# A change to a kernel

A Trainium2 kernel in Tile for eight cores. Each change is traced through the code before it is run; then its result is given, and at the end why.

## The inputs

From the reference program:

~~~python
D_MODEL = 1024
BATCH = 1
SEQ = 512
DEPTH = 2
CHUNK = 64
Q_BLOCK = 128
HEAD_DIM = 64
FOX_HEADS = 4
SB_HEADS = 4
SWA_HEADS = 8
SWA_KV_HEADS = 1
SWA_GROUP = SWA_HEADS // SWA_KV_HEADS
SWA_WINDOW = 128
WINDOW_CHUNKS = SWA_WINDOW // CHUNK
D_MIX = (FOX_HEADS + SB_HEADS + SWA_HEADS) * HEAD_DIM
FOX_W = FOX_HEADS * HEAD_DIM
SB_W = SB_HEADS * HEAD_DIM
SWA_W = SWA_HEADS * HEAD_DIM
SWA_KV_W = SWA_KV_HEADS * HEAD_DIM
IN_SPLITS = (FOX_W, FOX_W, FOX_W, FOX_HEADS, SB_W, SB_W, SB_W, SWA_W, SWA_KV_W, SWA_KV_W)
IN_COLS = sum(IN_SPLITS)
D_FF = 4 * D_MODEL
NUM_BUCKETS = 32
MAX_DISTANCE = 128
EPS = 1e-6
kernel_name = "hymba_style_fox_stickbreak_swa_sink_block"
_drawn_inputs = setup_float32
def setup_float32(seed: int = 0) -> dict:
    key = jax.random.key(0)
    ks = jax.random.split(key, 16)
    f32 = jnp.float32
    def gain(k, shape):
        return 1.0 + 0.02 * jax.random.normal(k, shape, f32)
    return {
        "x": jax.random.normal(ks[0], (BATCH, SEQ, D_MODEL), f32),
        "attn_norm_g": gain(ks[1], (DEPTH, D_MODEL)),
        "w_in": jax.random.normal(ks[2], (DEPTH, D_MODEL, IN_COLS), f32) * D_MODEL ** -0.5,
        "b_forget": jax.random.uniform(ks[3], (DEPTH, FOX_HEADS), f32, minval=1.0, maxval=4.0),
        "fox_q_norm_g": gain(ks[4], (DEPTH, HEAD_DIM)),
        "fox_k_norm_g": gain(ks[5], (DEPTH, HEAD_DIM)),
        "swa_q_norm_g": gain(ks[6], (DEPTH, HEAD_DIM)),
        "swa_k_norm_g": gain(ks[7], (DEPTH, HEAD_DIM)),
        "swa_sinks": 0.5 * jax.random.normal(ks[8], (DEPTH, SWA_HEADS), f32),
        "rel_bias": 0.5 * jax.random.normal(ks[9], (NUM_BUCKETS, SWA_HEADS), f32),
        "group_norm_g": gain(ks[10], (DEPTH, D_MIX)),
        "w_out": jax.random.normal(ks[11], (DEPTH, D_MIX, D_MODEL), f32) * D_MIX ** -0.5,
        "mlp_norm_g": gain(ks[12], (DEPTH, D_MODEL)),
        "w_up": jax.random.normal(ks[13], (DEPTH, D_MODEL, D_FF), f32) * D_MODEL ** -0.5,
        "w_down": jax.random.normal(ks[14], (DEPTH, D_FF, D_MODEL), f32) * D_FF ** -0.5,
    }
def setup_float32(seed=0):
    import zlib
    import numpy as np
    out = dict(_drawn_inputs(seed))
    spreads = {}
    factors = {'fox_q_norm_g': 8.0,
     'fox_k_norm_g': 7.959,
     'swa_q_norm_g': 5.359,
     'swa_k_norm_g': 5.168,
     'swa_sinks': 64.0,
     'group_norm_g': 3.053,
     'mlp_norm_g': 2.999}
    for name, (base, spread) in spreads.items():
        noise = np.random.default_rng([zlib.crc32(name.encode()), seed]).standard_normal(out[name].shape)
        drawn = base * np.exp(spread * noise) if base else spread * noise
        out[name] = jnp.asarray(drawn.astype(out[name].dtype))
    for name, factor in factors.items():
        out[name] = (out[name] * factor).astype(out[name].dtype)
    return out
def setup_inputs():
    return {k: jnp.asarray(v).astype(jnp.bfloat16) for k, v in setup_float32(0).items()}
~~~

## The kernel

This version passes the check below. Parts that the changes do not touch are left out, as marked.

~~~python
import math
import numpy as np
import ml_dtypes
import concourse.bass as bass
from concourse import mybir
AF = mybir.ActivationFunctionType
ALU = mybir.AluOpType
AX = mybir.AxisListType
BF = mybir.dt.bfloat16
HF = mybir.dt.float16
F32 = mybir.dt.float32
GROUPS = [list(range(8))]
# ... lines 13 to 59 left out
    cf[:, :, 0] = 1.0
    cf[1, :64, 0] = 0.0
    cf[:, :, 1] = 1.0 - cf[:, :, 0]
    return big, offs, cf, oneh
def kernel(tc, ins, outs):
    nc = tc.nc
    pid = nc.partition_id()
    is_sb = pid >= 4
    out = outs[0]
    big, offs, cf_np, oneh_np = _consts()
    cbig_d = nc.inline_tensor(big, name="cbig")
    cf_d = nc.inline_tensor(cf_np, name="cf")
    oneh_d = nc.inline_tensor(oneh_np, name="oneh")
    tab_d = nc.dram_tensor("tab", [8, 192], BF, kind="Internal")
    def bc(ap, shape):
        return ap.to_broadcast(shape)
    with (
# ... lines 77 to 89 stand in the diff
            if len(shape) == 3:
                return a.rearrange("p (a b) -> p a b", a=shape[1])
            return a.rearrange("p (a b c) -> p a b c", a=shape[1], b=shape[2])
        mm = nc.tensor.matmul
# ... lines 94 to 101 stand in the diff
        cfm = sb.tile([128, 2], F32, name="cfm")
        oneh = sb.tile([32, 192], BF, name="oneh_s")
        xo = sb.tile([64, 1024], BF, name="xo")
        rel = sb.tile([32, 8], BF, name="rel")
        G = sb.tile([16, 128], BF, name="grow")
        G1 = sb.tile([32, 128], BF, name="grow1")
        G2 = sb.tile([4, 128], BF, name="grow2")
        sk = sb.tile([128, 2, 2], BF, name="sk")
        W = [sb.tile([128, 8, 385], BF, name=f"w_in{l}") for l in range(L)]
        WO = [sb.tile([128, 8, 1024], BF, name=f"w_o{l}") for l in range(L)]
        WU = [sb.tile([128, 8, 512], BF, name=f"w_u{l}") for l in range(L)]
        WD = [sb.tile([128, 4, 1024], BF, name=f"w_d{l}") for l in range(L)]
        base = pid * 64 + is_sb * 516
        hd4 = pid % 4
        def load_w_in(l):
            src = ins["w_in"][l]
            r = []
# ... lines 119 to 125 left out
        with tc.manual_schedule(engines={mybir.EngineType.PE, mybir.EngineType.SP, mybir.EngineType.DVE, mybir.EngineType.Activation}):
# ... lines 127 to 166 left out
            identity = sb.tile([128, 128], BF, name="identity")
# ... lines 168 to 178 left out
            wt = sb.tile([128, 512], BF, name="wt")
            nc.vector.memset(wt[:], 0.0)
            onesf = sb.tile([64, 128], F32, name="onesf")
            nc.vector.memset(onesf[:], 1.0)
            def mean_sq(x, pS):
                xsq = wk.tile([128, 8, 64], BF, name="xsq")
                act(xsq[:], x[:], AF.Square)
                for c in range(8):
                    mm(pS[:, 0:64], cst("mean"), xsq[:, c, :], start=(c == 0), stop=(c == 7), skip_group_check=True)
                mean_col(pS, xsq)
            def mean_col(pS, xsq):
                for c in range(8):
                    for h in range(2):
                        mm(pS[64 * h:64 * h + 64, 64:65], xsq[:, c, :], cst("mean")[:, 0:1], start=(c == 0), stop=(c == 7), skip_group_check=True)
            def row_scale(pS, name):
                ln = sb.tile([128, 64], F32, name="ln" + name)
                act(ln[:], pS[:, 0:64], AF.Ln, bias=epsc)
                al = sb.tile([128, 64], F32, name="al" + name)
                act(al[:], ln[:], AF.Exp, scale=-0.5)
                nc.vector.tensor_scalar(al[:], al[:], 1.0, None, ALU.min)
                return ln, al
            def row_col(pS, name):
                c = sb.tile([128, 1], F32, name="ac" + name)
                act(c[:], pS, AF.Ln, bias=epsc)
                act(c[:], c[:], AF.Exp, scale=-1.0)
                nc.vector.tensor_scalar(c[:], c[:], 1.0, None, ALU.min)
                return c
            def scaled_ms(pS, al2, name):
                so = sb.tile([128, 1], F32, name="so" + name)
                stt(so[:], pS, EPS, al2[:], ALU.add, ALU.mult)
                return so
            def send_rows(dst, x, c0, c1, gidx, al):
                for c in range(c0, c1):
                    stt(dst[:, c, :], x[:, c, :], gcol[:, gidx + c:gidx + c + 1], al[:], ALU.mult, ALU.mult)
            xres = sb.tile([128, 8, 64], F32, name="xres")
            gcol = sb.tile([128, 48], F32, name="gcol")
            sqx = wk.tile([64, 1024], BF, name="sqx")
            ms0 = sb.tile([128, 1], F32, name="ms0")
            msh = sb.tile([64, 2], F32, name="msh")
            act(sqx[:, 0:512], xo[:, 0:512], AF.Square, scale=1.0 / 32, accum_out=msh[:, 0:1])
# ... lines 219 to 235 stand in the diff
            warm(2)
            l0 = sb.tile([128, 1], F32, name="l0")
            act(l0[0:64, :], ms0[0:64, :], AF.Ln, bias=epsc[0:64, :])
            a0 = sb.tile([128, 1], F32, name="a0")
# ... lines 240 to 246 stand in the diff
                    mm(pxs[:, 64 * c:64 * c + 64], xsc[:, 128 * c:128 * c + 128], ident[0:64, 0:64], start=True, stop=True, skip_group_check=True)
            warm(7)
            hX = big8("hX", [128, 8, 8, 64])
            sX = sb.tile([128, 8], F32, name="sX")
            xgX = sb.tile([128, 8, 64], HF, name="xgX")
            with tc.collective(replica_groups=GROUPS, shared_outs=[hX, sX[:]], sems=5) as cc:
                for p in range(4):
                    s = slice(2 * p, 2 * p + 2)
                    tt(xgX[:, s, :], pxs[:, 128 * p:128 * p + 128].rearrange("p (c f) -> p c f", c=2), bc(gcol[:, s].unsqueeze(2), [128, 2, 64]), ALU.mult)
                    inc = cc.remote_dma_broadcast_einops(hX[:, s], xgX[:, s, :], remote_sem=cc.sems[p], repeat="R p c f -> S p c R f")
                    cc.wait_inc(cc.sems[p], inc, acquire=[hX[:, s]])
                al2x = row_col(ms0[:, 0:1], "x")
                so = scaled_ms(ms0[:, 0:1], al2x, "x")
                inc = cc.remote_dma_broadcast_einops(sX[:].unsqueeze(2), so[:], remote_sem=cc.sems[4], repeat="R p f -> S p R f")
                cc.wait_inc(cc.sems[4], inc, acquire=[sX[:]])
# ... lines 262 to 268 stand in the diff
            warm(3)
            nc.sync.dma_start(out=tab_d[:, :], in_=tab_s[:])
            load_small()
            def toep_ap(start, np_, nf):
                a = tab_d[bass.ds(pid, 1), start:start + nf]
                return bass.AP(a.tensor, a.offset, [[1, np_], [1, nf]])
            nc.sync.dma_start(out=BR[0:64, :], in_=toep_ap(0, 64, 128))
            nc.sync.dma_start(out=BR[64:128, 0:64], in_=toep_ap(64, 64, 64))
            nc.sync.dma_start(out=BR[64:128, 64:128], in_=toep_ap(0, 64, 64))
            nc.sync.dma_start(out=cb[:], in_=cbig_d[:, :])
            load_gains()
            late = load_wo(0) + load_mlp(0) + load_w_in(1)
            RT = sb.tile([128, 4, 386], HF, name="RT")
            RW = RT[:, :, 0:384].rearrange("p j (g d) -> p j g d", g=6)
            VE = sb.tile([128, 4, 64], HF, name="VE")
            nc.gpsimd.memset(VE[:], 0.0)
            def in_proj(l, hT, pj, piece):
                for j in range(4):
# ... lines 287 to 296 stand in the diff
            nc.vector.tensor_copy(gA[:], pg[:, 0:2])
            tt(gB[:], gA[:], pg[:, 2:4], ALU.mult)
            nc.vector.tensor_scalar(gA[:], gB[:], cfm[:, 0:1], cfm[:, 1:2], ALU.mult, ALU.add)
            nc.vector.tensor_scalar(gA[:], gA[:], 0.125, None, ALU.mult)
            for p in range(2, 4):
                in_proj(0, hT, pj, (2 * p, 2 * p + 2))
            skf = sb.tile([128, 2, 2], F32, name="skf")
            act(skf[:], sk[:], AF.Copy)
        def row_stats(l, sgat):
            sc = wk.tile([128, 4], F32, name="sc")
            rs = wk.tile([128, 4], F32, name="rs")
            for h in range(2):
                r = slice(64 * h, 64 * h + 64)
                nc.gpsimd.tensor_scalar(sc[r], sgat[r, h::2], EPS, None, ALU.mult)
                act(rs[r], sgat[r, h::2], AF.Ln)
            act(rs[:], rs[:], AF.Exp, scale=-0.5)
            return sc, rs
        def normed(l, pj, sc, rs, QT, KT, norm, gate, gin):
# ... lines 315 to 318 left out
            def squares(j):
                act(sq[:, j, :], pj[j][:, 0:256], AF.Square, scale=0.125)
# ... lines 321 to 323 left out
            def values(j):
                act(RT[:, j, 256:384], pj[j][:, 256:384], AF.Copy, scale=rs[:, j:j + 1])
# ... lines 326 to 335 left out
            def apply(j):
                tt(RW[:, j, 0:4, :], pj[j][:, 0:256].rearrange("p (g d) -> p g d", g=4), bc(T[:, j, 0:4].unsqueeze(2), [128, 4, 64]), ALU.mult)
            def turn(j, pk, pq):
                for i, pt in enumerate((pq, pk)):
                    mm(pt[:, 128 * (j % 2):128 * (j % 2) + 128], RW[:, j, 2 * i:2 * i + 2, :], ident, start=(j % 2 == 0), stop=True, skip_group_check=True)
            def key(j, pt):
                act(KT[:, 128 * j:128 * j + 256], pt[:, 0:256], AF.Copy)
            def query(j, pt):
                nc.vector.tensor_scalar(QT[:, 128 * j:128 * j + 256], pt[:, 0:256], gA[:, l:l + 1], None, ALU.mult)
            zr = pz.tile([128, 512], F32, name="zr")
            warm(9, zr)
# ... lines 347 to 351 left out
            gin(1)
            scale_arg(0)
            scale_ln(0)
            gin(2)
            scale_exp(0)
            sums(2)
            gin(3)
            sums(3)
            gate[0]()
            values(3)
            scale_arg(2)
            scale_ln(2)
            gate[1]()
            scale_exp(2)
            apply(0)
            gate[2]()
# ... lines 368 to 381 stand in the diff
            apply(3)
            gate[7](q0)
            warm(2, zr)
            turn(3, k2, q2)
            warm(1, zr)
            mm(zr[:], anti, bc(BR[:].unsqueeze(1), [128, 4, 128]), start=True, stop=False, skip_group_check=True)
            mm(zr[:, 0:128], anti, NT[:], start=False, stop=False, skip_group_check=True)
            gate[5]()
            query(0, q0)
            key(2, k2)
            query(2, q2)
            gate[8]()
            gate[6]()
            nc.gpsimd.tensor_copy(VE[0:64, :, :], RW[0:64, :, 4, :])
            nc.gpsimd.tensor_copy(VE[64:128, 1:4, :], RW[64:128, 0:3, 4, :])
            return zr
        def swa_logits(zr, QT, KT):
            for c in range(8):
                j, o = c // 2, c % 2
                q = QT[64:128, 64 * c:64 * c + 64]
                if o:
                    mm(zr[64:128, 128 * j:128 * j + 128], q, KT[64:128, 64 * c - 64:64 * c + 64], start=False, stop=True, skip_group_check=True)
                else:
                    mm(zr[0:64, 128 * j:128 * j + 64], q, KT[64:128, 64 * c:64 * c + 64], start=False, stop=True, skip_group_check=True)
                    if c:
                        mm(zr[0:64, 128 * j + 64:128 * j + 128], q, KT[64:128, 64 * c - 64:64 * c], start=False, stop=True, skip_group_check=True)
        def swa_max(l, zr):
            mx = wk.tile([128, 4], F32, name="mx")
            nc.vector.tensor_reduce(mx[:], zr[:].rearrange("p (j k) -> p j k", j=4), AX.X, ALU.max)
            nm = wk.tile([128, 4], F32, name="nm")
            nc.vector.tensor_scalar(nm[:], mx[:], skf[:, 0, l:l + 1], -1.0, ALU.max, ALU.mult)
            return nm
        def swa_exp(l, zr, nm):
            es = wk.tile([128, 4], F32, name="es")
            act(es[:], nm[:], AF.Exp, bias=skf[:, 0, l:l + 1])
            P = wk.tile([128, 512], HF, name="Ps")
            sm = wk.tile([128, 4], F32, name="sms")
            for j in range(4):
                act(P[:, 128 * j:128 * j + 128], zr[:, 128 * j:128 * j + 128], AF.Exp, bias=nm[:, j:j + 1], accum_out=sm[:, j:j + 1])
            return P, sm, es
        def swa_diag(sm, es):
            tt(sm[:], sm[:], es[:], ALU.add)
            nc.vector.reciprocal(sm[:], sm[:])
            r = []
            for j in range(4):
                dg = wk.tile([128, 128], HF, name=f"dgs{j}")
                nc.vector.tensor_scalar(dg[:], ident, sm[:, j:j + 1], None, ALU.mult)
# ... lines 429 to 435 stand in the diff
            return pt, PT
        def swa_out(PT, po):
            for c in range(8):
                j = c // 2
# ... lines 440 to 447 stand in the diff
            nch = wk.tile([128, 2, 4], BF, name="nch")
            rows = wk.tile([2, 512], BF, name="rows")
            f1 = wk.tile([128, 4], F32, name="f1")
            f2 = wk.tile([128, 4], F32, name="f2")
            nlf = wk.tile([128, 4], F32, name="nlf")
            nh = wk.tile([128, 2, 4], BF, name="nh")
            def gate(j):
                act(f1[:, j:j + 1], pj[j][:, 384:385], AF.Identity, scale=rs[:, j:j + 1], bias=skf[:, 1, l:l + 1])
            def gate0():
                nc.vector.tensor_scalar(f2[:], f1[:], -1.0, 30.0, ALU.mult, ALU.min)
            def gate1():
                act(f2[:], f2[:], AF.Exp)
            def gate2():
                act(f2[:], f2[:], AF.Ln, bias=1.0)
            def gate3():
                stt(nlf[:], f1[:], -1.0, f2[:], ALU.mult, ALU.max)
                nc.vector.tensor_copy(nh[:, 0, :], nlf[:])
                tt(nh[:, 1, :], nlf[:], nh[:, 0, :], ALU.subtract)
            pcr = []
            def gate4(pt):
                pc = pt[:, 256:260]
                mm(pc, cpre, nh[:, 0, :], start=False, stop=False, skip_group_check=True)
                mm(pc, cpre, nh[:, 1, :], start=False, stop=False, skip_group_check=True)
                for i in range(3):
                    for h in range(2):
                        mm(pc[:, i + 1:4], ones, bc(nh[:, h, i:i + 1], [128, 3 - i]), start=False, stop=(i == 2 and h == 1), skip_group_check=True)
            def gate7(pt):
                pc = pt[:, 256:260]
# ... lines 476 to 482 stand in the diff
            def gate6():
                act(rows[:], pcr[0][0:2, :], AF.Copy)
# ... lines 485 to 491 stand in the diff
                return z
            def logits(j, z):
                n = 128 * (j + 1)
                mm(z[:, 0:n], QT[0:64, 128 * j:n], KT[0:64, 0:n], start=False, stop=False, skip_group_check=True)
                mm(z[:, 0:n], ones[0:2, :], rows[:, 0:n], start=False, stop=True, skip_group_check=True)
                return z
            def top(j, z):
                nc.vector.tensor_reduce(nmf[:, j:j + 1], z[:, 0:128 * (j + 1)], AX.X, ALU.max, negate=True)
            def soft(j, z):
                n = 128 * (j + 1)
                P = wk.tile([128, 512], HF, name=f"Pf{j}")
                act(P[:, 0:n], z[:, 0:n], AF.Exp, bias=nmf[:, j:j + 1], accum_out=smf[:, j:j + 1])
                return P
            def diag(j):
                nc.vector.reciprocal(smf[:, j:j + 1], smf[:, j:j + 1])
                dg = wk.tile([128, 128], HF, name=f"dgf{j}")
# ... lines 508 to 514 stand in the diff
            def out_of(j, PT):
                for i in range(j + 1):
                    mm(po[j // 2][0:64, 128 * (j % 2):128 * (j % 2) + 128], RW[:, i, 5, :], PT[:, 128 * i:128 * i + 128], start=(i == 0), stop=(i == j), skip_group_check=True)
            zs = []
            def masks():
                zs.extend(zmask(j) for j in (3, 2))
            zr = normed(l, pj, sc, rs, QT, KT, (0, 1, 2, 3), (gate0, gate1, gate2, gate3, gate4, gate5, gate6, gate7, masks), gate)
            swa_logits(zr, QT, KT)
            z3, z2 = zs
            logits(3, z3)
            nm = swa_max(l, zr)
            logits(2, z2)
# ... lines 527 to 574 stand in the diff
                return z
            def clip(j, z):
                n = 128 * (j + 1)
                a = wk.tile([128, n], F32, name=f"az{j}")
                nc.vector.tensor_scalar(a[:, 0:n], z[:, 0:n], 30.0, None, ALU.min)
                return a
            def e(j, a):
                act(a[:, 0:128 * (j + 1)], a[:, 0:128 * (j + 1)], AF.Exp)
            def ln1(j, a):
                act(a[:, 0:128 * (j + 1)], a[:, 0:128 * (j + 1)], AF.Ln, bias=1.0)
            def soft2(j, z, a):
                n = 128 * (j + 1)
                lt = wk.tile([128, 512], HF, name=f"Pf{j}")
                stt(lt[:, 0:n], z[:, 0:n], 60000.0, a[:, 0:n], ALU.min, ALU.max)
                return lt
            def sums(j, z, ls):
                for i in range(j + 1):
                    lt = ls[:, 128 * i:128 * i + 128]
                    mm(z[:, 128 * i:128 * i + 128], cst("ntri"), lt, start=False, stop=(i == j), skip_group_check=True)
                    if i:
                        mm(z[:, 0:128 * i], cst("nones"), bc(lt.unsqueeze(1), [128, i, 128]), start=False, stop=(i == j), skip_group_check=True)
# ... lines 596 to 600 left out
            def out_of(j, p):
                for i in range(j + 1):
                    mm(po[j // 2][0:64, 128 * (j % 2):128 * (j % 2) + 128], RW[:, i, 5, :], p[:, 128 * i:128 * i + 128], start=(i == 0), stop=(i == j), skip_group_check=True)
            zr = normed(l, pj, sc, rs, QT, KT, (1, 3), [lambda *_: None] * 9, lambda j: None)
            z3 = logits(3)
            z2 = logits(2)
            swa_logits(zr, QT, KT)
            z1 = logits(1)
            z01.append(z1)
            z0 = logits(0)
            a3 = clip(3, z3)
            a2 = clip(2, z2)
            e(3, a3)
            nm = swa_max(l, zr)
            e(2, a2)
            ln1(3, a3)
            ln1(2, a2)
            l3 = soft2(3, z3, a3)
            a1 = clip(1, z1)
            a0 = clip(0, z0)
            sums(3, z3, l3)
            l2 = soft2(2, z2, a2)
            e(1, a1)
            sums(2, z2, l2)
            e(0, a0)
            ln1(1, a1)
            ln1(0, a0)
# ... lines 628 to 642 stand in the diff
            w0 = weights(0, z0)
            swa_out(PTS, po)
            out_of(2, w2)
# ... lines 646 to 651 stand in the diff
        al2c = al2x
        sgat = sX
        for l in range(L):
            if l:
                late = load_wo(1) + load_mlp(1)
                after(late, last_d)
            QT = sb.tile([128, 512], HF, name=f"QT{l}")
            KT = sb.tile([128, 512], HF, name=f"KT{l}")
            msg = sb.tile([128, 512], HF, name=f"msg{l}")
            sc, rs = row_stats(l, sgat)
            ordered = {mybir.EngineType.PE, mybir.EngineType.DVE, mybir.EngineType.Activation}
            with tc.If(pid < 4) as cmp:
                with tc.manual_schedule(engines=ordered):
                    fox(l, pj, sc, rs, QT, KT, msg)
            with cmp.Else():
                with tc.manual_schedule(engines=ordered):
                    stick(l, pj, sc, rs, QT, KT, msg)
            with tc.manual_schedule(engines={mybir.EngineType.PE}):
                oR = sb.tile([128, 8, 64], HF, name=f"oR{l}")
                with tc.collective(replica_groups=GROUPS, shared_outs=[oR[:]], sems=1) as cc:
                    inc = cc.remote_dma_broadcast_einops(
                        oR[:], msg[:].rearrange("p (s f) -> p s f", s=8), remote_sem=cc.sems[0], rearrange="R p S f -> S p R f")
                    cc.wait_inc(cc.sems[0], inc, acquire=[oR[:]])
                sq = wk.tile([128, 8, 64], BF, name="sqo")
                tt(sq[:, 0:4], oR[:, 0:4], oR[:, 0:4], ALU.mult)
# ... lines 677 to 683 stand in the diff
                    mm(pgn[:, 0:64], cst("mswa"), sq[:, 4 + i, :], start=False, stop=False, skip_group_check=True)
                    mm(pgn[:, 64:128], cst("mswa"), sq[:, i, :], start=False, stop=(i == 3), skip_group_check=True)
                warm(6)
                Tl = wk.tile([128, 2, 64], F32, name="Tl")
                Tg = wk.tile([128, 2, 64], HF, name="Tg")
                act(Tl[:].rearrange("p a f -> p (a f)"), pgn[:, 0:128], AF.Ln, bias=epsc)
                act(Tg[:], Tl[:], AF.Exp, scale=-0.5)
                mix = wk.tile([128, 2, 4, 64], HF, name="mix")
                tt(mix[:], og[:].rearrange("p (a r) f -> p a r f", a=2), bc(Tg[:].unsqueeze(2), [128, 2, 4, 64]), ALU.mult)
                mixf = mix[:].rearrange("p a r f -> p (a r) f")
                xm = sb.tile([128, 8, 64], F32, name=f"xm{l}")
                xg = sb.tile([128, 8, 64], HF, name=f"xg{l}")
# ... lines 696 to 702 stand in the diff
                                mm(px[:, 64 * (c - c0):64 * (c - c0) + 64], WO[l][:, R, 128 * c:128 * c + 128], mixf[:, R, :],
                                   start=(R == 0), stop=(R == 7), skip_group_check=True)
                        s = slice(c0, c1)
                        tt(xm[:, s, :], px[:, 0:64 * n].rearrange("p (c f) -> p c f", c=n), xcur[:, s, :], ALU.add)
# ... lines 707 to 722 stand in the diff
                            for h in range(2):
                                act(xmr[:, 512 * h:512 * h + 512], px[h][0:64, :], AF.Copy)
                U = []
                for f in range(4):
                    for k in range(4, 8):
                        mm(pU[f][:], WU[l][:, k, 128 * f:128 * f + 128], hM[:, k], start=False, stop=(k == 7))
                    u = wk.tile([128, 512], HF, name=f"u{f}")
                    act(u[:], pU[f][:], AF.Relu, scale=1.0 / 16)
                    tt(u[:], u[:], u[:], ALU.mult)
                    U.append(u)
                lnm, aln = row_scale(pSm, f"m{l}")
                r2 = sb.tile([128, 64], F32, name=f"r2{l}")
                act(r2[:], lnm[:], AF.Exp, scale=-1.0)
                a2 = sb.tile([128, 64], F32, name=f"a2{l}")
                stt(a2[:], al[:], 256.0, al[:], ALU.mult, ALU.mult)
                ia = sb.tile([128, 64], F32, name=f"ia{l}")
                nc.vector.reciprocal(ia[:], a2[:])
                stt(r2[:], ia[:], 65536.0, r2[:], ALU.mult, ALU.mult)
                al = aln
                alc = al2c
                al2 = row_col(pSm[:, 64:65], f"m{l}")
                D = big8(f"D{l}", [128, 8, 8, 64])
                DR = big8(f"DR{l}", [128, 8, 8, 64])
                xn = sb.tile([128, 8, 64], F32, name=f"xn{l}")
                last = l == L - 1
                if not last:
                    hN = big8(f"hN{l}", [128, 8, 8, 64])
                    sG = sb.tile([128, 8], F32, name=f"sG{l}")
                    xgn = sb.tile([128, 8, 64], HF, name=f"xgn{l}")
                    shared = [DR, hN, sG[:]]
                    nsem = 11
                else:
                    r2c = sb.tile([64, 1], F32, name="r2c")
                    yrow = sb.tile([64, 1024], BF, name="yrow")
                    yp = [bigp.tile([128, 4096], BF, tag="big8", name=f"yall{p}")[0:64, :].rearrange("p (a b c) -> p a b c", a=2, b=8) for p in range(2)]
                    yall = [yp[0][:, 0], yp[0][:, 1], yp[1][:, 0], yp[1][:, 1, :, 0:128], yp[1][:, 1, :, 128:256]]
                    shared = [DR] + yp
                    nsem = 10
                xs = wk.tile([128, 8, 64], BF, name="xs")
# ... lines 762 to 768 stand in the diff
                                    mm(pD[c - c0][:], WD[l][:, f, 128 * c:128 * c + 128], U[f][:], start=(f == 0), stop=(f == 3))
                                if fs[-1] == 3:
                                    act(D[:, c].rearrange("p s f -> p (s f)"), pD[c - c0][:], AF.Copy)
# ... lines 772 to 782 stand in the diff
                                    mm(pR[:, 128 * (c - c0):128 * (c - c0) + 128], DR[:, c, R:R + 2, :], ident, start=(R == 0 and c == c0), stop=(R == 6), skip_group_check=True)
                            ys = slice(128 * c0, 128 * c1)
                            yt = wk.tile([64, 256], F32, name="yt")
                            stt(yt[:, 0:128 * n], pR[64:128, 0:128 * n], r2c[:, 0:1], xmr[:, ys], ALU.mult, ALU.add)
                            stt(yrow[:, ys], pR[0:64, 0:128 * n], r2c[:, 0:1], yt[:, 0:128 * n], ALU.mult, ALU.add)
                            inc = cc.remote_dma_broadcast_einops(yall[p], yrow[:, ys], remote_sem=cc.sems[5 + p], repeat="R p f -> S p R f")
                            cc.wait_inc(cc.sems[5 + p], inc, acquire=[yall[p]])
                            return
                        for R in range(8):
                            mm(pR[:, 0:64 * n], ident, DR[:, s, R, :], start=(R == 0), stop=(R == 7))
                        t = wk.tile([128, 2, 64], F32, name="t")
                        tt(t[:, 0:n], pR[:, 0:64 * n].rearrange("p (c f) -> p c f", c=n), bc(r2[:].unsqueeze(1), [128, n, 64]), ALU.mult)
                        tt(xn[:, s, :], t[:, 0:n], xm[:, s, :], ALU.add)
                        send_rows(xgn, xn, c0, c1, 8, al)
                        inc = cc.remote_dma_broadcast_einops(hN[:, s], xgn[:, s, :], remote_sem=cc.sems[5 + p], repeat="R p c f -> S p c R f")
                        cc.wait_inc(cc.sems[5 + p], inc, acquire=[hN[:, s]])
                        act(xs[:, s, :], xn[:, s, :], AF.Square)
                    if last:
                        stt(r2c[:], pSm[0:64, 64:65], EPS, alc[0:64, :], ALU.add, ALU.mult)
                        nc.vector.reciprocal(r2c[:], r2c[:])
                        nc.vector.tensor_scalar(r2c[:], r2c[:], 256.0, None, ALU.mult)
                    down(0)
                    down(1)
                    down(2)
                    total(0)
                    down(3)
                    down(4)
                    total(1)
                    if last:
                        total(2)
                        total(3)
# ... lines 814 to 827 stand in the diff
                        so = scaled_ms(pS2[:, 64:65], al2, "n")
                        last_d = nc.vector.tensor_copy(gB[:, 0:1], so[:])
                        inc = cc.remote_dma_broadcast_einops(sG[:].unsqueeze(2), so[:], remote_sem=cc.sems[10], repeat="R p f -> S p R f")
                        cc.wait_inc(cc.sems[10], inc, acquire=[sG[:]])
                        in_proj(1, hT, pj, PIECES[3])
                        in_proj(1, hT, pj, PIECES[4])
            if not last:
                xcur = xn
                _, al = row_scale(pS2, "n")
                al2c = row_col(pS2[:, 64:65], "n")
                sgat = sG
            else:
                for p in range(4):
                    nc.sync.dma_start(
                        out=out[0, :, 256 * p:256 * p + 256].rearrange("(r p) d -> p r d", p=64), in_=yp[p // 2][:, p % 2])
~~~

## The check

Each version is built for the chip and then run in the instruction-level simulator with its race detector on. The run must end, and the outputs must be finite and agree with the reference within bounds. A version can fail by a data race, a semaphore race, a deadlock, NaN or inf, wrong values, a read of memory that it has not written, or a refusal by the build. The simulator fills memory that was never written with NaN and refuses most reads of bytes that still belong to an earlier tile. Tile gives a tile its slot at its first write; tiles of one tag take their slots in the order in which the code first writes them, while other ready work may be reordered; a deadlock over slots is found when the kernel is built. The race detector takes semaphore waits and drains, with what follows from them, as order. Queue order serves between TensorE's matmuls and transposes, except in the row-tile case below; on another engine it does not order a compute instruction's write after an earlier compute instruction's read, whatever the distance. It also counts as data races, when nothing orders them, two engines on one PSUM bank and 32-partition quadrant, reads included; two matmuls from different row tiles of one tiling mode into one bank and quadrant; and two Pool instructions in which different Q7 cores both read or both write the same 16 partitions, the cores being counted from each operand's start partition. A wait on an engine's compute instruction covers its earlier compute instructions. Most reads of SBUF or PSUM bytes last written under another tensor's name are refused, padding included.

## Change 1, to the kernel above

~~~diff
--- before.py
+++ after.py
@@ -77,13 +77,13 @@
         tc.sbuf_pool(name="sb", bufs=1) as sb,
         tc.sbuf_pool(name="wk", bufs=1) as wk,
         tc.sbuf_pool(name="bigp", bufs=4) as bigp,
-        tc.psum_pool(name="ps", bufs=7) as pp,
+        tc.psum_pool(name="ps", bufs=1) as pp,
         tc.psum_pool(name="pz", bufs=1) as pz,
     ):
         nc.scalar.preload_act_table_set("natural_log_exp_and_others")
-        def ps(name, dt=F32):
+        def ps(name, b, dt=F32):
             n = 512 if dt == F32 else 1024
-            return pp.tile([128, n], dt, tag="b", name=name)
+            return pp.tile([128, n], dt, tag=f"b{b}", name=name)
         def big8(name, shape):
             t = bigp.tile([128, 4096], HF, tag="big8", name=name)
             a = t[0:shape[0], :]
@@ -94,8 +94,8 @@
         act = nc.scalar.activation
         tt = nc.vector.tensor_tensor
         stt = nc.vector.scalar_tensor_tensor
-        def warm(n, pool=None):
-            t = ps("warm") if pool is None else pool if pool is not pz else pz.tile([128, 512], F32, name="zr")
+        def warm(n, t=None):
+            t = pz.tile([128, 512], F32, name="zr") if t is None else t
             for _ in range(n):
                 mm(t[:], wt[:, 0:128], wt[:], start=True, stop=True, skip_group_check=True)
         cb = sb.tile([128, big.shape[1]], BF, name="cb")
@@ -219,17 +219,17 @@
             nc.vector.tensor_tensor_reduce(sqx[:, 512:1024], xo[:, 512:1024], xo[:, 512:1024], 1.0 / 1024, 0.0, ALU.mult, ALU.add, msh[:, 1:2])
             for h in range(2):
                 tt(ms0[64 * h:64 * h + 64, :], msh[:, 0:1], msh[:, 1:2], ALU.add)
-            pgx = ps("pg", BF)
+            pgx = ps("pg", 0, BF)
             nc.tensor.transpose(pgx[:, 0:16], G[0:16, :], ident[0:16, 0:16])
             nc.vector.tensor_copy(gcol[:, 0:16], pgx[:, 0:16])
-            px = ps("pxo", BF)
+            px = ps("pxo", 1, BF)
             for c in range(8):
                 nc.tensor.transpose(px[:, 64 * c:64 * c + 64], xo[:, 128 * c:128 * c + 128], ident[0:64, 0:64])
             BR = sb.tile([128, 128], BF, name="BR")
             NT = sb.tile([128, 128], BF, name="NT")
             nc.gpsimd.memset(NT[:], 0.0)
             nc.gpsimd.memset(NT[64:128, 64:128], NEG)
-            pt = ps("ptab")
+            pt = ps("ptab", 2)
             mm(pt[0:8, 0:192], rel[:, :], oneh[:, :], start=True, stop=True)
             tab_s = sb.tile([8, 192], BF, name="tab_s")
             nc.vector.tensor_copy(tab_s[:], pt[0:8, 0:192])
@@ -240,7 +240,7 @@
             act(a0[0:64, :], l0[0:64, :], AF.Exp, scale=-0.5)
             nc.vector.tensor_scalar(a0[0:64, :], a0[0:64, :], 1.0, None, ALU.min)
             xsc = sb.tile([64, 1024], HF, name="xsc")
-            pxs = ps("pxs")
+            pxs = ps("pxs", 4)
             for p in range(4):
                 nc.vector.tensor_scalar(xsc[:, 256 * p:256 * p + 256], xo[:, 256 * p:256 * p + 256], a0[0:64, 0:1], None, ALU.mult)
                 for c in (2 * p, 2 * p + 1):
@@ -262,7 +262,7 @@
             act(xres[:].rearrange("p c f -> p (c f)"), px[:, 0:512], AF.Copy)
             dga = sb.tile([64, 64], F32, name="dga")
             nc.vector.tensor_scalar(dga[:], ident[0:64, 0:64], a0[0:64, 0:1], None, ALU.mult)
-            pa = ps("pa")
+            pa = ps("pa", 5)
             mm(pa[:, 0:64], onesf[:], dga[:], start=True, stop=True)
             al = sb.tile([128, 64], F32, name="alx")
             nc.vector.tensor_copy(al[:], pa[:, 0:64])
@@ -287,10 +287,10 @@
                     for k in range(*piece):
                         mm(pj[j][:, 0:385], hT[:, k, 128 * j:128 * j + 128], W[l][:, k, :], start=(k == 0), stop=(k == 7))
             hT = hX.rearrange("p c r f -> p c (r f)")
-            pj = [ps(f"pj{j}") for j in range(4)]
+            pj = [ps(f"pj{j}", j) for j in range(4)]
             for p in range(2):
                 in_proj(0, hT, pj, (2 * p, 2 * p + 2))
-            pg = ps("pg2", BF)
+            pg = ps("pg2", 6, BF)
             nc.tensor.transpose(pg[:, 0:4], G2[:, :], ident[0:4, 0:4])
             gA = sb.tile([128, 2], F32, name="gA")
             gB = sb.tile([128, 2], F32, name="gB")
@@ -368,14 +368,14 @@
             apply(1)
             values(0)
             values(2)
-            k0, q0 = ps("pk0"), ps("pq0")
+            k0, q0 = ps("pk0", 4), ps("pq0", 5)
             turn(0, k0, q0)
             gate[3]()
             turn(1, k0, q0)
             warm(1, zr)
             apply(2)
             gate[4](q0)
-            k2, q2 = ps("pk2"), ps("pq2")
+            k2, q2 = ps("pk2", 6), ps("pq2", 0)
             turn(2, k2, q2)
             key(0, k0)
             values(1)
@@ -429,7 +429,7 @@
                 r.append(dg)
             return r
         def swa_flip(P, dgs):
-            pt = ps("pts")
+            pt = ps("pts", 5)
             for j in range(4):
                 mm(pt[:, 128 * j:128 * j + 128], P[:, 128 * j:128 * j + 128], dgs[j][:], start=True, stop=True, skip_group_check=True)
             PT = wk.tile([128, 512], HF, name="PTs")
@@ -440,8 +440,8 @@
                 o = po[c // 4][64:128, 64 * (c % 4):64 * (c % 4) + 64]
                 p = PT[:, 64 * c:64 * c + 64]
                 mm(o, RW[:, j, 4, :] if c % 2 else VE[:, j, :], p, start=True, stop=True, skip_group_check=True)
-        def gains():
-            pg = ps("pg3", BF)
+        def gains(b):
+            pg = ps("pg3", b, BF)
             nc.tensor.transpose(pg[:, 0:32], G1[:, :], ident[0:32, 0:32])
             nc.vector.tensor_copy(gcol[:, 16:48], pg[:, 0:32])
         def fox(l, pj, sc, rs, QT, KT, msg):
@@ -476,7 +476,7 @@
                 nc.vector.tensor_copy(nch[:, 0, :], pc)
                 tt(nch[:, 1, :], pc, nch[:, 0, :], ALU.subtract)
             def gate5():
-                pr = ps("pr")
+                pr = ps("pr", 1)
                 for i in range(4):
                     mm(pr[0:2, 128 * i:128 * i + 128], nch[:, :, i], ident, start=True, stop=True, skip_group_check=True)
                 pcr.append(pr)
@@ -485,7 +485,7 @@
             nmf, smf = wk.tile([128, 4], F32, name="nmf"), wk.tile([128, 4], F32, name="smf")
             z01 = []
             def zmask(j):
-                z = ps("zrow") if j else z01[0][:, 256:384]
+                z = ps("zrow", 5 - j if j > 1 else 4) if j else z01[0][:, 256:384]
                 if j == 1:
                     z01.append(z)
                 mm(z[:, 128 * j:128 * j + 128], ident, cst("masku"), start=bool(j), stop=False, skip_group_check=True)
@@ -508,7 +508,7 @@
                 nc.vector.tensor_scalar(dg[:], ident, smf[:, j:j + 1], None, ALU.mult)
                 return dg
             def flip(j, P, dg):
-                pt = ps("ptf")
+                pt = ps("ptf", {3: 6, 2: 0, 1: 1}[j]) if j else pt2[:, 384:512]
                 for i in range(j + 1):
                     mm(pt[:, 128 * i:128 * i + 128], P[:, 128 * i:128 * i + 128], dg[:], start=True, stop=True, skip_group_check=True)
                 return pt, wk.tile([128, 512], HF, name=f"PT{j}")
@@ -527,48 +527,47 @@
             z1, z0 = zmask(1), zmask(0)
             logits(1, z1)
             logits(0, z0)
-            warm(3)
             top(3, z3)
             Ps, sm, es = swa_exp(l, zr, nm)
             top(2, z2)
             top(1, z1)
             top(0, z0)
             P3 = soft(3, z3)
+            P2 = soft(2, z2)
+            P1 = soft(1, z1)
+            P0 = soft(0, z0)
+            warm(3)
             dgs = swa_diag(sm, es)
             ptS, PTS = swa_flip(Ps, dgs)
-            P2 = soft(2, z2)
             d3 = diag(3)
             pt3, PT3 = flip(3, P3, d3)
-            warm(4)
+            d2 = diag(2)
+            pt2, PT2 = flip(2, P2, d2)
+            d1 = diag(1)
+            d0 = diag(0)
+            po = [ps("po0", 2), ps("po1", 3)]
             act(PTS[:], ptS[:], AF.Copy)
-            P1 = soft(1, z1)
-            d2 = diag(2)
-            po = [ps("po0"), ps("po1")]
+            nc.vector.tensor_copy(PT3[:], pt3[:])
+            pt1, PT1 = flip(1, P1, d1)
+            pt0, PT0 = flip(0, P0, d0)
             swa_out(PTS, po)
-            pt2, PT2 = flip(2, P2, d2)
-            nc.vector.tensor_copy(PT3[:], pt3[:])
-            P0 = soft(0, z0)
-            d1 = diag(1)
-            pt1, PT1 = flip(1, P1, d1)
+            act(PT2[:, 0:384], pt2[:, 0:384], AF.Copy)
+            act(PT0[:, 0:128], pt0[:, 0:128], AF.Copy)
             out_of(3, PT3)
-            act(PT2[:, 0:384], pt2[:, 0:384], AF.Copy)
-            d0 = diag(0)
-            pt0, PT0 = flip(0, P0, d0)
+            nc.vector.tensor_copy(PT1[:, 0:256], pt1[:, 0:256])
             out_of(2, PT2)
-            nc.vector.tensor_copy(PT1[:, 0:256], pt1[:, 0:256])
-            act(PT0[:, 0:128], pt0[:, 0:128], AF.Copy)
             nc.vector.tensor_copy(msg[:, 256:512], po[1][:, 0:256])
             out_of(1, PT1)
             out_of(0, PT0)
             if l == 0:
-                gains()
+                gains(4)
             act(msg[:, 0:256], po[0][:, 0:256], AF.Copy)
             warm(8)
         def stick(l, pj, sc, rs, QT, KT, msg):
             z01 = []
             def logits(j):
                 n = 128 * (j + 1)
-                z = ps("zT") if j else z01[0][:, 256:384]
+                z = ps("zT", 5 - j if j > 1 else 4) if j else z01[0][:, 256:384]
                 for i in range(j + 1):
                     mm(z[:, 128 * i:128 * i + 128], KT[0:64, 128 * i:128 * i + 128], QT[0:64, 128 * j:n], start=(i == 0 and j > 0), stop=False, skip_group_check=True)
                 mm(z[:, 128 * j:n], ident, cst("masks"), start=False, stop=True, skip_group_check=True)
@@ -628,15 +627,13 @@
             Ps, sm, es = swa_exp(l, zr, nm)
             l1 = soft2(1, z1, a1)
             l0 = soft2(0, z0, a0)
-            if l == 0:
-                gains()
             sums(1, z1, l1)
             sums(0, z0, l0)
             w3 = weights(3, z3)
             dgs = swa_diag(sm, es)
             ptS, PTS = swa_flip(Ps, dgs)
             w2 = weights(2, z2)
-            po = [ps("po0"), ps("po1")]
+            po = [ps("po0", 6), ps("po1", 0)]
             out_of(3, w3)
             act(PTS[:], ptS[:], AF.Copy)
             w1 = weights(1, z1)
@@ -646,6 +643,8 @@
             nc.vector.tensor_copy(msg[:, 256:512], po[1][:, 0:256])
             out_of(1, w1)
             out_of(0, w0)
+            if l == 0:
+                gains(1)
             act(msg[:, 0:256], po[0][:, 0:256], AF.Copy)
             warm(8)
         xcur = xres
@@ -677,7 +676,7 @@
                 act(sq[:, 4:8], oR[:, 4:8], AF.Square)
                 og = wk.tile([128, 8, 64], HF, name="og")
                 nc.gpsimd.tensor_tensor(og[:], oR[:], bc(gcol[:, 16 + 16 + 8 * l:16 + 24 + 8 * l].unsqueeze(2), [128, 8, 64]), ALU.mult)
-                pgn = ps("pgn")
+                pgn = ps("pgn", 5)
                 for i in range(4):
                     mm(pgn[:, 0:128], cst("mfull"), sq[:, i::4, :], start=(i == 0), stop=False, skip_group_check=True)
                 for i in range(4):
@@ -696,7 +695,7 @@
                 hM = big8(f"hM{l}", [128, 8, 8, 64])
                 with tc.collective(replica_groups=GROUPS, shared_outs=[hM], sems=5) as cc:
                     for p, (c0, c1) in enumerate(((0, 1), (1, 2), (2, 4), (4, 6), (6, 8))):
-                        px = ps("px")
+                        px = ps("px", (1, 4, 6, 0, 2)[p])
                         n = c1 - c0
                         for c in range(c0, c1):
                             for R in range(8):
@@ -707,16 +706,16 @@
                         send_rows(xg, xm, c0, c1, 16 + 8 * l, al)
                         inc = cc.remote_dma_broadcast_einops(hM[:, s], xg[:, s, :], remote_sem=cc.sems[p], repeat="R p c f -> S p c R f")
                         cc.wait_inc(cc.sems[p], inc, acquire=[hM[:, s]])
-                warm(6, pz)
-                pU = [ps(f"pU{f}") for f in range(4)]
-                pSm = ps("pS")
+                warm(6)
+                pU = [ps(f"pU{f}", (3, 5, 1, 4)[f]) for f in range(4)]
+                pSm = ps("pS", 6)
                 for k in range(4):
                     for f in range(4):
                         mm(pU[f][:], WU[l][:, k, 128 * f:128 * f + 128], hM[:, k], start=(k == 0), stop=False)
                     if k == 3:
                         mean_sq(xm, pSm)
                         if l == L - 1:
-                            px = [ps("pxr") for _ in range(2)]
+                            px = [ps("pxr", b) for b in (0, 2)]
                             for c in range(8):
                                 nc.tensor.transpose(px[c // 4][0:64, 128 * (c % 4):128 * (c % 4) + 128], xm[:, c, :], identf)
                             xmr = sb.tile([64, 1024], F32, name="xmr")
@@ -762,7 +761,7 @@
                 with tc.collective(replica_groups=GROUPS, shared_outs=shared, sems=nsem) as cc:
                     def down(p):
                         c0, c1 = PIECES[p]
-                        pD = [ps("pD") for c in range(c0, c1)]
+                        pD = [ps("pD", (0, 2, 3, 5, 1, 4, 0, 2)[c]) for c in range(c0, c1)]
                         for fs in ((0, 1, 2), (3,)) if p == 0 else ((0, 1, 2, 3),):
                             for c in range(c0, c1):
                                 for f in fs:
@@ -772,11 +771,11 @@
                         s = slice(c0, c1)
                         inc = cc.remote_dma_broadcast_einops(DR[:, s], D[:, s], remote_sem=cc.sems[p], rearrange="R p c S f -> S p c R f")
                         cc.wait_inc(cc.sems[p], inc, acquire=[DR[:, s]])
-                    def total(p, pR=None):
+                    def total(p):
                         c0, c1 = PIECES[p]
                         n = c1 - c0
                         s = slice(c0, c1)
-                        pR = pR or ps("pR")
+                        pR = ps("pR", (6, 6, 5, 4, 6)[p])
                         if last:
                             for c in range(c0, c1):
                                 for R in range(0, 8, 2):
@@ -814,14 +813,14 @@
                         total(4)
                     else:
                         hT = hN.rearrange("p c r f -> p c (r f)")
-                        pR2, pR3, pS2 = ps("pR2"), ps("pR3"), ps("pS2")
-                        pj = [ps(f"pj{j}") for j in range(4)]
-                        total(2, pR2)
+                        pj = [ps(f"pj{j}", j) for j in range(4)]
+                        total(2)
                         in_proj(1, hT, pj, PIECES[0])
-                        total(3, pR3)
-                        total(4, pR2)
+                        total(3)
+                        total(4)
                         in_proj(1, hT, pj, PIECES[1])
                         in_proj(1, hT, pj, PIECES[2])
+                        pS2 = ps("pS2", 5)
                         for c in range(8):
                             mm(pS2[:, 0:64], cst("mean"), xs[:, c, :], start=(c == 0), stop=(c == 7), skip_group_check=True)
                         mean_col(pS2, xs)
~~~

### Trace

1. Hunks in the diff's order.
 - Pools: `ps` goes from 7 slots under one tag to `bufs=1` with tags `b0`..`b6`; `ps(name, b, dt)`.
 - `warm(n, t=None)`: default target is now a `pz` tile `zr`.
 - Prologue: `pg` b0, `pxo` b1, `ptab` b2, `pxs` b4, `pa` b5, `pj0..3` b0..b3, `pg2` b6.
 - `normed`: k0 b4, q0 b5, k2 b6, q2 b0. `swa_flip`: b5. `gains(b)`.
 - fox: `pr` b1; z3 b2, z2 b3, z1 b4 (z0 in z1); flips 3, 2, 1 in b6, b0, b1, flip 0 in `pt2[:, 384:512]`; body reordered; po b2, b3; `gains(4)`.
 - stick: z as in fox; po b6, b0; `gains(1)` moved to the end.
 - Tail: pgn b5; px b1, b4, b6, b0, b2; pU b3, b5, b1, b4; pS b6; pxr b0, b2; pD by column; pR b6, b6, b5, b4, b6; pS2 b5.

2. Space and calls. Seven tags of 2 KiB (512 fp32 or 1024 bf16) plus `zr` of 2 KiB make 16384 bytes a partition, which is PSUM's 16 KiB exactly, as the Trainium skill gives it (PSUM: 8 banks of 2 KiB). Every printed `ps(` call carries a bank. `warm(6, pz)` became `warm(6)`, so no printed call passes a pool where a tile is now expected. Calls with `zr` use that tile. `total(p)` has no printed caller with a second argument.

3. Prologue. Is a bank retaken while its holder awaits a read? b0: `pgx` is read into `gcol` before pj0 exists. b1: `px` is read by `act(xres[...], px[:, 0:512], AF.Copy)`, ahead of `in_proj`. b2: `pt` is read by `tab_s`. b3 is fresh for pj3. The `pxs` reads into `xgX`, the `pa` read into `al`, and the pg2 reads into gA and gB all precede `normed`. None of those readers needs the later tile, so no cycle arises.

4. `normed`. First write of k0 (b4) and q0 (b5) is `turn(0, k0, q0)`; pxs and pa are finished. q2 in b0 must wait for pj[0]. Its late readers are `apply(0)` on DVE and `values(0)` on ACT, both in the code before `turn(2, k2, q2)`. Does either need something PE issues after turn(2)? `apply(0)` needs T, `values(0)` needs rs; neither does. `gin(0)` and the squares are in lines left out, and by data flow the squares feed T. `pr` in b1 waits for `apply(1)` and `values(1)`, the latter placed after `key(0, k0)`; key(0) needs turn(1), earlier on PE. Closed.

5. fox masks. `masks()` writes z3 in b2 and z2 in b3, so pj[2] and pj[3] must be free: `values(2)`, `values(3)`, `apply(2)`, `apply(3)` all precede, and turn(3) already waits for apply(3). z1 in b4 follows `key(0, k0)`. z0 shares z1's bank: the j=1 mask uses start=True and clears the bank's bits, so the j=0 mask with start=False overwrites columns 256:384. The slice lies outside z1's columns 0:256. Closed.

6. If/Else. pj is held from outside and read in both branches; can its slot be retaken inside the first? In the 7-slot version pj0..3, k0, q0 and k2 fill seven, and q2 is an eighth, written before `key(0, k0)` frees k0. That version therefore already had to reuse a pj slot inside the branch, and it builds. The need is the same here, with pj[0] named.

7. fox body, traced per engine.
 - PE: logits 3, 2, 1, 0; warm(3); flip S (b5); flip 3 (b6); flip 2 (b0); flip 1 (b1); flip 0; swa_out; out_of 3, 2, 1, 0; gains.
 - ACT: swa_exp; soft 3, 2, 1, 0; PTS; PT2; PT0; msg.
 - DVE: swa_max; tops; swa_diag; diag 3, 2, 1, 0; PT3; PT1; msg; gcol.
 warm(3) takes a new `zr` tile, so PE waits for swa_max and swa_exp on the old one. Those need only PE work already issued (the matmuls into `zr`, up to swa_logits). Each flip needs its diag, and each diag its soft; none waits on a later PE instruction. b5: q0's last reads are gate7 and `query(0, q0)`. b6: `key(2, k2)`. b0: `query(2, q2)`. b1: gate[6] copies pr into rows, which logits(3) already consumes. Closed.

8. po in b2 and b3 replaces z3 and z2, whose readers are top and soft of 3 and 2. soft(3) and soft(2) feed flip 3 and flip 2, which PE issues before `swa_out(PTS, po)`, its first write. No cycle. `swa_out` writes partitions 64:128 with start and stop; `out_of` writes 0:64, other quadrants, so start bits do not cross. Within one half, j=3 ends before j=2 starts.

9. flip 0 inside pt2. Could its start=True spoil flip 2's data? The Trainium skill says `first_mm` clears bits, not data (PSUM, rule 2), and flip 2's three blocks are each start and stop, filling 0:384. flip 0 fills 384:512 under the same tile, so PT0's read is of written bytes. Could ACT's read of `pt2[:, 0:384]` meet PE's flip 0 in b0? The copy is coded after flip 0 and on the same tensor, so Tile orders ACT after it by bank; PE writes b0 no more in fox. Python: `pt2` is a local of fox read by closure, assigned before `flip(0, ...)` runs. Closed.

10. fox end and stick. `gains(4)` replaces z1 (with z0) after soft(1) and soft(0); DVE copies it. In stick z3, z2, z1 take b2, b3, b4 after `normed`; q0 in b5 is read by query(0) before pts; k2 and q2 are read by key(2) and query(2) before po takes b6 and b0. `gains(1)` replaces pj[1], last read in `normed`. gcol[16:48] is first consumed after the branches (`og`, `send_rows`), so the later move loses nothing.

11. Tail to the MLP. pgn in b5 follows pts, read by the PTS copy. px: b1 (pt1, pg3 or pj1), b4 (pg3, or z1), b6 (pt3, or po0), b0 (pt2, or po1), b2 (po0, or z3); all are read inside the branches. pU: b3 (po1 or z2), b5 (pgn, read into Tl, which feeds mix and so px), b1 and b4 (px 0 and 1, read into xm). pS in b6 follows px 2. pxr in b0 and b2 follow px 3 and 4, read by the xm adds that feed the transposes.

12. Down and total. PIECES is left out; the widths in `yall` (256, 256, 256, 128, 128) imply (0,2),(2,4),(4,6),(6,7),(7,8). down(0): b0, b2; down(1): b3, b5; down(2): b1, b4; down(3): b0; down(4): b2. The first two follow px or pxr (copied to xmr), the next four follow pU, which the Relu reads produce U from. The second use of b0 and b2 waits for the D copies. total(0) in b6 replaces pSm: are all its reads coded earlier? row_scale, row_col and, in the last layer, `stt(r2c[:], pSm[0:64, 64:65], ...)` all stand before `down(0)`. total(1) in b6 waits for total(0)'s DVE reads, which depend on earlier PE work only. total(2) b5 follows pD of c=3, total(3) b4 that of c=5, total(4) b6 total(1).

13. Layer change. pj0..3 first write after total(2): b0 held c=6, b1 c=4, b2 c=7, b3 c=2, all copied by ACT. pS2 in b5 follows total(2)'s read. Its later readers, row_scale and row_col, stand before layer 1's If, where q0 takes b5. Semaphores and collective order are unchanged.

14. Weighing. No fault was found on any bank or in the orders of PE, ACT and DVE. The riskiest new access is flip 0's write into pt2's bank beside ACT's `act(PT2[:, 0:384], pt2[:, 0:384], AF.Copy)`; it closes because `pt0, PT0 = flip(0, P0, d0)` is coded ahead of that copy on the same tile. Next is the pinned reuse of pj[0] by q2, closed by `values(0)` and `apply(0)` before `turn(2, k2, q2)`. The forecast is a pass, with a small reserve for the lines left out.

Verdict before the run: it passes the check (chance of passing: 90 in 100).

### Result

The version deadlocked.

~~~text
concourse.bass_interp.DeadlockException: Deadlock detected!
Tile pq2_415 (needed by I-416, InstMatmult from kernel.py::340) is waiting for a slot of tag 'b0' of pool 'ps' (bufs=1); all of that tag's slots are held by pj0_289.
If the tiles on a line above must be live at the same time, raise bufs= for their tag or give some of them another tag.
Core 0, ins I-417, InstMatmult from kernel.py::340 deadlocked waiting for instruction I-416, InstMatmult from kernel.py::340 to start in instruction I-417
Core 0, ins I-423, InstMatmult from kernel.py::100 deadlocked waiting for instruction I-417, InstMatmult from kernel.py::340 to start in instruction I-423
Core 0, ins I-424, InstMatmult from kernel.py::100 deadlocked waiting for instruction I-423, InstMatmult from kernel.py::100 to start in instruction I-424
Core 0, ins I-425, InstMatmult from kernel.py::340 deadlocked waiting for instruction I-416, InstMatmult from kernel.py::340 to start in instruction I-425
Core 0, ins I-425, InstMatmult from kernel.py::340 deadlocked waiting for instruction I-424, InstMatmult from kernel.py::100 to start in instruction I-425
Core 0, ins I-427, InstMatmult from kernel.py::100 deadlocked waiting for instruction I-426, InstMatmult from kernel.py::340 to start in instruction I-427
Core 0, ins I-427, InstMatmult from kernel.py::100 deadlocked waiting for instruction I-424, InstMatmult from kernel.py::100 to start in instruction I-427
Core 0, ins I-428, InstMatmult from kernel.py::387 deadlocked waiting for instruction I-427, InstMatmult from kernels/tile_own_b
~~~

## Trying a fix

I-416, the first matmul of `turn(2, k2, q2)` (line 340), writes pq2_415 and needs `b0`, which pj0_289 holds; I-417, I-423 and the rest queue behind it, and the message is cut. `apply(0)` and `values(0)` in fox are not the last readers: the Else arm reads pj[0] too, so the first arm cannot free it. Step 6 is wrong: with seven slots, pj0..3, q0, k0 and q2 filled them, and k2, written after q2, could wait for `key(0, k0)` on ACT. The change pinned q2 to b0. Every tile of the fox arm must fit in b4, b5 and b6. The same slip stands at pr, z3, z2, the flips and po. Stick's z3, z2, po1 and `gains(1)` also take pj banks, and are moved so as not to rest on a release inside an arm.

~~~diff
--- before.py
+++ after.py
@@ -376,5 +376,5 @@
             apply(2)
             gate[4](q0)
-            k2, q2 = ps("pk2", 6), ps("pq2", 0)
+            k2, q2 = ps("pk2", 4), ps("pq2", 6)
             turn(2, k2, q2)
             key(0, k0)
@@ -430,5 +430,5 @@
             return r
         def swa_flip(P, dgs):
-            pt = ps("pts", 5)
+            pt = ps("pts", 4)
             for j in range(4):
                 mm(pt[:, 128 * j:128 * j + 128], P[:, 128 * j:128 * j + 128], dgs[j][:], start=True, stop=True, skip_group_check=True)
@@ -477,5 +477,5 @@
                 tt(nch[:, 1, :], pc, nch[:, 0, :], ALU.subtract)
             def gate5():
-                pr = ps("pr", 1)
+                pr = ps("pr", 5)
                 for i in range(4):
                     mm(pr[0:2, 128 * i:128 * i + 128], nch[:, :, i], ident, start=True, stop=True, skip_group_check=True)
@@ -486,5 +486,5 @@
             z01 = []
             def zmask(j):
-                z = ps("zrow", 5 - j if j > 1 else 4) if j else z01[0][:, 256:384]
+                z = ps("zrow", {3: 4, 2: 6, 1: 5}[j]) if j else z01[0][:, 256:384]
                 if j == 1:
                     z01.append(z)
@@ -509,5 +509,5 @@
                 return dg
             def flip(j, P, dg):
-                pt = ps("ptf", {3: 6, 2: 0, 1: 1}[j]) if j else pt2[:, 384:512]
+                pt = ps("ptf", {3: 6, 2: 5, 1: 4}[j]) if j else pt2[:, 384:512]
                 for i in range(j + 1):
                     mm(pt[:, 128 * i:128 * i + 128], P[:, 128 * i:128 * i + 128], dg[:], start=True, stop=True, skip_group_check=True)
@@ -546,5 +546,5 @@
             d1 = diag(1)
             d0 = diag(0)
-            po = [ps("po0", 2), ps("po1", 3)]
+            po = [ps("po0", 6), ps("po1", 5)]
             act(PTS[:], ptS[:], AF.Copy)
             nc.vector.tensor_copy(PT3[:], pt3[:])
@@ -568,5 +568,5 @@
             def logits(j):
                 n = 128 * (j + 1)
-                z = ps("zT", 5 - j if j > 1 else 4) if j else z01[0][:, 256:384]
+                z = ps("zT", {3: 4, 2: 6, 1: 5}[j]) if j else z01[0][:, 256:384]
                 for i in range(j + 1):
                     mm(z[:, 128 * i:128 * i + 128], KT[0:64, 128 * i:128 * i + 128], QT[0:64, 128 * j:n], start=(i == 0 and j > 0), stop=False, skip_group_check=True)
@@ -634,5 +634,5 @@
             ptS, PTS = swa_flip(Ps, dgs)
             w2 = weights(2, z2)
-            po = [ps("po0", 6), ps("po1", 0)]
+            po = [ps("po0", 5), ps("po1", 6)]
             out_of(3, w3)
             act(PTS[:], ptS[:], AF.Copy)
@@ -645,5 +645,5 @@
             out_of(0, w0)
             if l == 0:
-                gains(1)
+                gains(4)
             act(msg[:, 0:256], po[0][:, 0:256], AF.Copy)
             warm(8)
~~~

No arm touches b0..b3 now. Fox runs b4 through k0, k2, z3, pts, pt1, pg3; b5 through q0, pr, z1, pt2, po1; b6 through q2, z2, pt3, po0. Each change of holder waits only for ACT or DVE reads whose PE inputs are issued earlier. Stick chains likewise. PSUM stays at 16 KiB. The risk is a fault in the tail that the deadlock hid, or a reader in a left-out line; both look small. Chance of passing: 85 in 100.

The patched version passed the check.

The run confirms the cure: the deadlock is gone and nothing hidden appeared, though not on a chip. It gives up the banks chosen in the arms: `k2` now waits for `key(0, k0)`. "must fit in b4, b5 and b6" is too strong: writing through `pj[0]` itself needs no slot. "the flips" holds for flips 2 and 1 only, "No arm touches b0..b3" for new tiles only. Stick's moves were not tested alone.

## Why change 1 failed

A tile's release depends on all its accessors, and an arm of `tc.If` is scheduled as one unit. `pj` is created before the `tc.If` and handed to both `fox` and `stick`, so the Else arm's reads hold its slots throughout the first arm. Before the change the shared tag protected these lines: a new tile could take any slot that came free, and three were left beside `pj`.

On a chip. The build stops while the instructions are being ordered, so no program exists and nothing reaches a chip.

The trace in hindsight. Step 6 asked the right question and closed it wrongly. It took the eighth tile as proof that the 7-slot version "already had to reuse a pj slot inside the branch", and ruled k0 out because `key(0, k0)` is coded after `turn(2, k2, q2)`. That ACT read needs only `turn(0, k0, q0)` and `turn(1, k0, q0)`, both ahead of turn(2) on PE. `turn` writes q2 before k2, so q2 was the seventh tile and k2 the eighth. Step 4 had already counted pj[0]'s readers in one arm only, though both calls, `fox(l, pj, sc, rs, QT, KT, msg)` and `stick(l, pj, sc, rs, QT, KT, msg)`, are printed. The same error stands in step 4 for `pr`, in step 5 for z3 and z2 of fox, in step 7 for the flips in b0 and b1, in step 8 for po, and in step 14 in "closed by `values(0)` and `apply(0)`". Step 10's claims for stick's z3 and z2 and `gains(1)` concern the Else arm and rest on the same error, though the message does not reach them. Step 7's warm(3) and step 9's flip into pt2 are not contradicted; the patched version keeps both.

To carry over. When a shared PSUM tag is split into one-slot tags, list for each tile first written before a `tc.If` its readers and writers in both arms and after the join. If one stands in either arm, the tile keeps its slot until the `tc.If` ends, and no new tile of that tag can be first written inside either arm.
